# A change to a kernel

A Trainium2 kernel in raw Bass. Each change is traced through the code before it is run; then its result is given, and at the end why.

## The inputs

From the reference program:

~~~python
D_MODEL = 1024
BATCH = 1
SEQ = 512
DEPTH = 2
DEC_BATCH = 1
DEC_SEQ = 256
PAST_LEN = 128
GRID_W = 64
NORM_EPS = 1e-6
GLA_HEADS = 4
GLA_DK = 64
GLA_DV = 128
GLA_RANK = 16
GLA_GATE_NORM = 16.0
GLA_CHUNK = 64
FNET_GROUPS = 4
FNET_GW = 128
ATTN_HEADS = 8
KV_HEADS = 2
HEAD_DIM = 128
ROPE_THETA = 10000.0
Q_BLOCK = 128
FFN_HIDDEN = -(-8 * D_MODEL // (3 * 256)) * 256
AB_IN = 2 * GLA_HEADS * GLA_DK + 2 * GLA_HEADS * GLA_DV + 2 * GLA_RANK + FNET_GROUPS * FNET_GW
AB_OUT = GLA_HEADS * GLA_DV + FNET_GROUPS * FNET_GW
C_IN = (ATTN_HEADS + 2 * KV_HEADS) * HEAD_DIM
kernel_name = 'hybrid_gla_fnet_axial_gqa_encoder'
_drawn_inputs = setup_inputs
def setup_inputs(seed: int = 0) -> dict:
    key = jax.random.key(seed)
    ks = jax.random.split(key, 24)
    ne = (DEPTH + 1) // 2
    no = DEPTH // 2
    f32 = jnp.float32
    def nrm(k, shape, scale):
        return jax.random.normal(k, shape, f32) * scale
    def gain(k, shape):
        return 1.0 + 0.01 * jax.random.normal(k, shape, f32)
    return {
        'x_prompt': nrm(ks[0], (BATCH, SEQ, D_MODEL), 1.0),
        'x_sample': nrm(ks[1], (DEC_BATCH, DEC_SEQ, D_MODEL), 1.0),
        'ab_norm': gain(ks[2], (ne, D_MODEL)),
        'ab_w_in': nrm(ks[3], (ne, D_MODEL, AB_IN), D_MODEL ** -0.5),
        'gla_up_f': nrm(ks[4], (ne, GLA_RANK, GLA_HEADS * GLA_DK), GLA_RANK ** -0.5),
        'gla_bias_f': nrm(ks[5], (ne, GLA_HEADS * GLA_DK), 0.1),
        'gla_up_b': nrm(ks[6], (ne, GLA_RANK, GLA_HEADS * GLA_DK), GLA_RANK ** -0.5),
        'gla_bias_b': nrm(ks[7], (ne, GLA_HEADS * GLA_DK), 0.1),
        'gla_out_norm': gain(ks[8], (ne, GLA_DV)),
        'ab_w_out': nrm(ks[9], (ne, AB_OUT, D_MODEL), AB_OUT ** -0.5),
        'c_norm': gain(ks[10], (no, D_MODEL)),
        'c_w_in': nrm(ks[11], (no, D_MODEL, C_IN), D_MODEL ** -0.5),
        'c_q_norm': gain(ks[12], (no, HEAD_DIM)),
        'c_k_norm': gain(ks[13], (no, HEAD_DIM)),
        'c_w_out': nrm(ks[14], (no, ATTN_HEADS * HEAD_DIM, D_MODEL), (ATTN_HEADS * HEAD_DIM) ** -0.5),
        'ffn_norm': gain(ks[15], (DEPTH, D_MODEL)),
        'ffn_w_gate': nrm(ks[16], (DEPTH, D_MODEL, FFN_HIDDEN), D_MODEL ** -0.5),
        'ffn_w_up': nrm(ks[17], (DEPTH, D_MODEL, FFN_HIDDEN), D_MODEL ** -0.5),
        'ffn_w_down': nrm(ks[18], (DEPTH, FFN_HIDDEN, D_MODEL), FFN_HIDDEN ** -0.5),
    }
def setup_inputs(seed=0):
    import zlib
    import numpy as np
    out = dict(_drawn_inputs(seed))
    spreads = {}
    factors = {'ab_norm': 5.455,
     'gla_bias_f': 4.393,
     'gla_bias_b': 4.549,
     'gla_out_norm': 8.0,
     'c_norm': 8.0,
     'c_q_norm': 23.482,
     'c_k_norm': 8.0,
     'ffn_norm': 5.987}
    for name, (base, spread) in spreads.items():
        noise = np.random.default_rng([zlib.crc32(name.encode()), seed]).standard_normal(out[name].shape)
        drawn = base * np.exp(spread * noise) if base else spread * noise
        out[name] = __import__('jax').numpy.asarray(drawn.astype(out[name].dtype))
    for name, factor in factors.items():
        out[name] = (out[name] * factor).astype(out[name].dtype)
    return out
~~~

## The kernel

This version passes the check below. Parts that the changes do not touch are left out, as marked.

~~~python
from contextlib import ExitStack
import numpy as np
import concourse.bass as bass
import concourse.mybir as mybir
from concourse.alu_op_type import AluOpType as ALU
ACT = mybir.ActivationFunctionType
F32 = mybir.dt.float32
F32R = mybir.dt.float32r
AX = mybir.AxisListType
P = 128
D = 1024
KT = D // P
SEQ, DEC = 512, 256
TOK = SEQ + DEC
TT = TOK // P
HALF = TOK // 2
HT = TT // 2
EPS = 1e-6
HEADS, DK, DV, RANK, CHUNK = 4, 64, 128, 16, 64
NCH = TOK // CHUNK
GATE_NORM = 16.0
FG, FW = 4, 128
AH, KVH, HD = 8, 2, 128
FFN = 2816
FT = FFN // P
CHUNKS = (8, 8, 6)
assert sum(CHUNKS) == FT
ROPE_THETA, GRID_W = 10000.0, 64
SLOT = KT * P
C_Q, C_K, C_V = 0, HEADS * DK, 2 * HEADS * DK
C_R = C_V + HEADS * DV
C_L = C_R + HEADS * DV
C_F = C_L + 2 * RANK
AB_UNITS = ([("l", 0, C_L)] + [("q", j, C_Q + P * j) for j in range(2)] + [("k", j, C_K + P * j) for j in range(2)]
            + [("v", j, C_V + P * j) for j in range(4)] + [("r", j, C_R + P * j) for j in range(4)]
            + [("f", j, C_F + P * j) for j in range(4)])
C_UNITS = ([("k", j, (AH + j) * HD) for j in range(KVH)] + [("v", j, (AH + KVH + j) * HD) for j in range(KVH)]
           + [("q", j, j * HD) for j in range(AH)])
QK = [(n, kind, j) for n, (kind, j, _) in enumerate(C_UNITS) if kind != "v"]
SEGMENTS = [("load", KT), ("ab", len(AB_UNITS)), ("fnet", 6), ("ab_out", KT)]
for _l in range(2):
    if _l:
        SEGMENTS += [("c", len(C_UNITS)), ("c_out", KT)]
    for _c, _t in enumerate(CHUNKS):
        SEGMENTS += [(f"gate_up{_l}{_c}", 2 * _t), (f"down{_l}{_c}", KT)]
SEGMENTS += [("store", KT)]
BASE, _n = {}, 0
for _name, _k in SEGMENTS:
    BASE[_name] = _n
    _n += _k
N_WEIGHTS = BASE["store"] - KT
FNET_END = BASE["ab_out"]
CHAIN = {"ab": 0, "o": 1, "ffn0": 1 + HEADS, "c": 2 + HEADS, "qk": 3 + HEADS, "ffn1": 3 + HEADS + len(QK)}
COL = {"ab": 0, "ffn0": KT, "c": 2 * KT, "ffn1": 3 * KT, "out": 4 * KT, "qn": 4 * KT + 1, "kn": 4 * KT + 2,
       "bias": 4 * KT + 3, "eps": 4 * KT + 7}
N_COL = 4 * KT + 8
SEQS = ((0, SEQ // CHUNK), (SEQ // CHUNK, NCH))
STATES = ([(c, c + 1, c == a) for a, b in SEQS for c in range(a, b - 1)],
          [(c, c - 1, c == b - 1) for a, b in SEQS for c in range(b - 1, a, -1)])
NS = len(STATES[0])
FIRSTS = ({a for a, _ in SEQS}, {b - 1 for _, b in SEQS})
STEPS, ITEMS, LAST_STEP = [], [], []
# ... lines 63 to 68 left out
HEAD_STEPS = len(STEPS) // AH
PLAN = {}
def _put(slot, *event):
    PLAN.setdefault(slot, []).append(event)
UNIT_OF = [n for n, _, _ in QK]
LAG = 3
for _i, (_n, _kind, _j) in enumerate(QK):
    _at = 8 * (_n + 1)
    if _kind == "q":
        for _r in range(HEAD_STEPS):
            _t = _j * HEAD_STEPS + _r
            _put(_at + 11 + _r + LAG, "flip", _t)
            if _t in LAST_STEP:
                _put(_at + 12 + _r + LAG, "values", LAST_STEP.index(_t))
                _put(_at + 13 + _r + LAG, "result", LAST_STEP.index(_t))
for _i, (_n, _kind, _j) in enumerate(QK):
    _at = 8 * (_n + 1)
    if _kind == "q":
        for _r in range(HEAD_STEPS):
            _put(_at + 11 + _r, "scores", _j * HEAD_STEPS + _r)
            _put(_at + 12 + _r, "softmax", _j * HEAD_STEPS + _r)
    _put(_at + 2, "sums", _i)
    _put(_at + (4 if _kind == "q" else 5), "turn", _i, 0)
    _put(_at + (6 if _kind == "q" else 5), "turn", _i, 1)
    _put(_at + 8, "split", _i)
SLOTS = max(PLAN) + 1
def broadcasts(g):
    return g + 1 if g < CHAIN["qk"] + KVH else CHAIN["qk"] + KVH + (g == CHAIN["ffn1"])
def reads(n):
    return n + 1 - max(0, min(n + 1, FNET_END) - BASE["fnet"])
def trunk_kernel(nc, x_prompt, x_sample, ab_w_in, ab_w_out, c_w_in, c_w_out, w_gate, w_up, w_down,
                 columns, up_pad, tables, rope, dft, y_prompt, y_sample):
    ctx = ExitStack()
    with ctx:
        place = [-(-nc.sbuf_base // 32) * 32]
        def at(name, shape, offset, dt=F32):
            return nc.alloc_sbuf_tensor_at(name, [P, *shape], dt, offset=offset)
        def fresh(nbytes):
            place[0] += -(-nbytes // 32) * 32
            return place[0] - -(-nbytes // 32) * 32
        KB3 = TOK * 4
        x = at("x", [KT, TOK], fresh(KT * KB3))
        A = fresh(2 * KT * KB3)
        B = fresh(2 * KT * KB3)
        Dreg = fresh(32768)
        Treg = fresh(6 * KB3)
# ... lines 115 to 132 left out
        pairA = at("pair_a", [KT, 2, TOK], A, F32R)
        pairB = at("pair_b", [KT, 2, TOK], B, F32R)
        T = [at(f"t{j}", [TOK], Treg + j * KB3) for j in range(6)]
# ... lines 136 to 148 left out
        kintok = at("kintok", [2, TT, 2, P], A + 6 * KB3)
        state = at("state", [NCH, 2, P], A + 10 * KB3)
        fpair = at("fpair", [2, 2, TOK], Dreg + 4 * KB3, F32R)
        wave = at("wave", [2, FG, TT, 2 * FW], A, F32R)
        kpair = at("kpair", [KVH, 2, TOK], Dreg, F32R)
        v_c = at("v_c", [TT, KVH * HD], Dreg + 4 * KB3)
        ropes = at("ropes", [2, TOK], Dreg + 6 * KB3)
        probs = [T[5], sumsq, upw]
        probs = [probs[0][:, 0:SEQ], probs[1][:, 0:SEQ], probs[2][:, :, :].rearrange("p a b -> p (a b)")]
        probsT = at("probs_t", [4, SEQ], Dreg + 8 * KB3)
        unit_ps = ctx.enter_context(nc.psum_tensor("unit_ps", [P, 2, 2, 512], F32))
        misc_ps = ctx.enter_context(nc.psum_tensor("misc_ps", [P, 4, 512], F32))
        def ups(n):
            return unit_ps[:, n % 2, :, 0:HALF]
        def two(ap):
            return ap.rearrange("p (a b) -> p a b", a=2)
        def sem(name):
            return ctx.enter_context(nc.semaphore(name))
        x_landed = [sem(f"x_landed{j}") for j in range(2)]
# ... lines 168 to 199 left out
        pT_done, pT_read, pv_done, pv_hi, pv_lo = (sem("pT_done"), sem("pT_read"), sem("pv_done"), sem("pv_hi"),
                                                   sem("pv_lo"))
        y_stored = sem("y_stored")
        def flip_bank(j):
            return misc_ps[:, 2, :] if j % 2 == 0 else unit_ps[:, 1, 0, :]
        values_bank = unit_ps[:, 1, 1, :]
        def wave_product(eng, i):
            if i < FG * HT - 1:
                eng.wait_ge(wave_done, i + 1)
            else:
                eng.wait_ge(unit_done, BASE["fnet"] + 1)
        def token_product(eng, part, g):
            if g < FG - 1:
                eng.wait_ge(y_done, (FG - 1) * part + g + 1)
            else:
                eng.wait_ge(unit_done, BASE["fnet"] + 5 + part)
        block = ctx.enter_context(nc.Block())
        @block.sync
        def _(sp):
            sp.dma_start(x_tok[:, 0:SEQ // P, :], x_prompt.rearrange("(m p) d -> p m d", p=P)).then_inc(x_landed[0], 16)
            sp.dma_start(x_tok[:, SEQ // P:, :], x_sample.rearrange("(m p) d -> p m d", p=P)).then_inc(x_landed[1], 16)
            def weights(w, src, kt, slot=None):
                s = w % 2 if slot is None else slot
                if slot is not None or w >= 2:
                    sp.wait_ge(lo_split, w - 1)
                sp.dma_start(raw[:, s, 0:kt, :], src.rearrange("(k p) n -> p k n", p=P)).then_inc(weights_landed[s], 16)
            def columns_of(w0, mat, count, kt):
                with sp.Fori(0, count // 2) as i:
                    for s in range(2):
                        weights(w0 + s + 2 * i, mat[:, bass.ds((2 * i + s) * P, P)], kt, slot=(w0 + s) % 2)
            for n, (_, _, c) in enumerate(AB_UNITS):
                weights(n, ab_w_in[:, c:c + P], KT)
            for j in range(6):
                w = BASE["fnet"] - KT + j
                sp.wait_ge(lo_split, w - 1)
                sp.dma_start(raw[:, w % 2, :, :], dft[j].rearrange("p (k n) -> p k n", k=KT)).then_inc(
                    weights_landed[w % 2], 16)
            columns_of(BASE["ab_out"] - KT, ab_w_out, KT, KT)
            for layer in range(2):
                if layer:
                    for n, (_, _, c) in enumerate(C_UNITS):
                        weights(BASE["c"] - KT + n, c_w_in[:, c:c + P], KT)
                    columns_of(BASE["c_out"] - KT, c_w_out, KT, KT)
                first = 0
                for c, tiles in enumerate(CHUNKS):
                    w0 = BASE[f"gate_up{layer}{c}"] - KT
                    with sp.Fori(0, tiles) as i:
                        for s, mat in enumerate((w_gate, w_up)):
                            weights(w0 + s + 2 * i, mat[layer][:, bass.ds((first + i) * P, P)], KT, slot=(w0 + s) % 2)
                    columns_of(BASE[f"down{layer}{c}"] - KT, w_down[layer][first * P:(first + tiles) * P, :], KT, tiles)
                    first += tiles
            for n in range(KT):
                sp.wait_ge(unit_read, reads(BASE["store"] + n))
                sl = slice(n * P, (n + 1) * P)
                sp.dma_start(y_prompt[:, sl].rearrange("(m p) d -> p m d", p=P),
                             y_tok[:, 0:SEQ // P, sl]).then_inc(y_stored, 16)
                sp.dma_start(y_sample[:, sl].rearrange("(m p) d -> p m d", p=P),
                             y_tok[:, SEQ // P:, sl]).then_inc(y_stored, 16)
            sp.wait_ge(y_stored, 32 * KT)
        @block.tensor
        def _(pe):
            def product3(out, w_hi, w_lo, m_hi, m_lo, start, stop):
                pe.matmul(out, w_hi, m_hi, start=start, stop=False)
                pe.matmul(out, w_hi, m_lo, start=False, stop=False)
                return pe.matmul(out, w_lo, m_hi, start=False, stop=stop)
            def linear(n, slot, pair, kt, waits, middle=None):
                pe.wait_ge(lo_split, n - KT + 1)
                pe.wait_ge(unit_read, waits[2])
                pe.wait_ge(waits[0], waits[1] - 1)
                for k in range(kt):
                    if k == kt - 1:
                        pe.wait_ge(waits[0], waits[1])
                    for h in range(2):
                        last = product3(unit_ps[:, slot, h, 0:HALF], whi[:, slot, k, :], wlo[:, slot, k, :],
                                        pair[:, k, 0, h * HALF:(h + 1) * HALF], pair[:, k, 1, h * HALF:(h + 1) * HALF],
                                        k == 0, k == kt - 1)
                last.then_inc(unit_done, 1)
            def linear_tokens(n, pair, waits):
                slot = n % 2
                pe.wait_ge(lo_split, n - KT + 1)
                pe.wait_ge(unit_read, waits[2])
                pe.wait_ge(waits[0], waits[1])
                for m in range(TT):
                    out = unit_ps[:, slot, m // HT, (m % HT) * P:(m % HT + 1) * P]
                    for k in range(KT):
                        last = product3(out, pair[:, k, 0, m * P:(m + 1) * P], pair[:, k, 1, m * P:(m + 1) * P],
                                        whi[:, slot, k, :], wlo[:, slot, k, :], k == 0, k == KT - 1)
                last.then_inc(unit_done, 1)
            def column_sums(g, squares):
                for m in range(TT):
                    last = pe.matmul(misc_ps[:, 0, 2 * m:2 * m + 2], squares[:, m * P:(m + 1) * P], ones[:, :],
                                     start=True, stop=True)
                last.then_inc(colsum_done, 1)
            def broadcast(g):
                pe.wait_ge(inv_done, g + 1)
                if g:
                    pe.wait_ge(bc_read, broadcasts(g) - 1)
                for m in range(TT):
                    last = pe.matmul(misc_ps[:, 1 + m // HT, (m % HT) * P:(m % HT + 1) * P],
                                     inv[:, g % 2, m:m + 1].to_broadcast([P, P]), ident, start=True, stop=True)
                last.then_inc(bc_done, 1)
            def trunk_norm(g, r):
                pe.wait_ge(sq_summed, KT * (r + 1))
                column_sums(g, sumsq)
                broadcast(g)
# ... lines 305 to 308 left out
            for n in range(KT):
                if n >= 2:
                    pe.wait_ge(unit_read, reads(n - 2))
                for m in range(TT):
                    last = pe.transpose(unit_ps[:, n % 2, m // HT, (m % HT) * P:(m % HT + 1) * P],
                                        x_tok[:, m, n * P:(n + 1) * P], ident)
                last.then_inc(unit_done, 1)
            for j, (kind, _, _) in enumerate(AB_UNITS):
                n = BASE["ab"] + j
                waits = (h_lo, KT, reads(n - 2))
                if kind == "v":
                    linear_tokens(n, pairA, waits)
                else:
                    linear(n, n % 2, pairA, KT, waits)
                if j == 0:
                    trunk_norm(CHAIN["ab"], 0)
# ... lines 325 to 360 left out
                def scores(m):
                    if d or m:
                        pe.wait_ge(att_masked, TT * d + m)
                    for h in range(HEADS):
                        last = pe.matmul(misc_ps[:, 2, h * P:(h + 1) * P], kin[:, h // 2, m * P:(m + 1) * P],
                                         qpad[:, h, m * P:(m + 1) * P], start=True, stop=True)
                    last.then_inc(att_done, 1)
# ... lines 368 to 434 left out
            last.then_inc(unit_done, 1)
            def out_projection(seg, pair, ready, count, kt):
                n0 = BASE[seg]
                with pe.Fori(0, KT // 2) as i:
                    for s in range(2):
                        linear(n0 + s + 2 * i, (n0 + s) % 2, pair, kt, (ready, count, reads(n0 + s - 2) + 2 * i))
            def ffn(layer, g, r, pair, acts):
                done = FT * layer
                for c, tiles in enumerate(CHUNKS):
                    n0 = BASE[f"gate_up{layer}{c}"]
                    def gate_up(i, between=None):
                        for s in range(2):
                            linear(n0 + s + 2 * i, (n0 + s) % 2, pair, KT,
                                   (h_lo, KT * (r + 1), reads(n0 + s - 2) + 2 * i))
                            if s == 0 and between:
                                between()
                    gate_up(0, (lambda: trunk_norm(g, r)) if c == 0 else None)
                    with pe.Fori(1, tiles) as i:
                        gate_up(i)
                    done += tiles
                    out_projection(f"down{layer}{c}", acts, act_lo, done, tiles)
            out_projection("ab_out", pairB, mixed_lo, HEADS + 2 * FG, KT)
            ffn(0, CHAIN["ffn0"], 1, pairA, pairB)
            def head_sums(i):
                pe.wait_ge(qk_sq, i + 1)
                bank = 3 if QK[i][1] == "q" else 0
                if i:
                    pe.wait_ge(rot_read, 2 * i)
                for m in range(TT):
                    last = pe.matmul(misc_ps[:, bank, 2 * m:2 * m + 2], T[1][:, m * P:(m + 1) * P], ones[:, :],
                                     start=True, stop=True)
                last.then_inc(colsum_done, 1)
            def turn(i, half):
                pe.wait_ge(qk_gain, i + 1)
                pe.wait_ge(root_done, CHAIN["qk"] + i + 1)
                if QK[i][1] == "q" and half:
                    pe.wait_ge(rot_read, 2 * i + 1)
                bank = 0 if QK[i][1] == "k" and half else 3
                pe.matmul(misc_ps[:, bank, 0:HALF], rot, T[2 + i % 2][:, half * HALF:(half + 1) * HALF],
                          start=True, stop=True).then_inc(rot_done, 1)
            def attention_scores(j):
                _, h, s0, ln, qt = STEPS[j]
                pe.wait_ge(qk_lo, KVH + h + 1)
                if j >= 2:
                    pe.wait_ge(s_exp, j - 1)
                q = slice(s0 + qt * P, s0 + (qt + 1) * P)
                kv = h // (AH // KVH)
                last = product3(misc_ps[:, j % 2, 0:ln], pairB[:, h, 0, q], pairB[:, h, 1, q],
                                kpair[:, kv, 0, s0:s0 + ln], kpair[:, kv, 1, s0:s0 + ln], True, True)
                last.then_inc(s_done, 1)
            def flip(j):
                ln = STEPS[j][3]
                pe.wait_ge(s_norm, j + 1)
                if j >= 2:
                    pe.wait_ge(pT_read, j - 1)
                for m in range(ln // P):
                    last = pe.transpose(flip_bank(j)[:, m * P:(m + 1) * P], probs[j % 3][:, m * P:(m + 1) * P], ident)
                last.then_inc(pT_done, 1)
            def values(a):
                h, s0, ln = ITEMS[a]
                kv = h // (AH // KVH)
                pe.wait_ge(pT_read, LAST_STEP[a] + 1)
                if a:
                    pe.wait_ge(pv_lo, a)
                for m in range(ln // P):
                    last = pe.matmul(values_bank[:, 0:ln], v_c[:, s0 // P + m, kv * HD:(kv + 1) * HD],
                                     probsT[:, m, 0:ln], start=m == 0, stop=m == ln // P - 1)
                last.then_inc(pv_done, 1)
            def between(slot):
                for what, i, *half in PLAN.get(slot, ()):
                    if what == "sums":
                        head_sums(i)
                    elif what == "turn":
                        if QK[i][1] == "k" and not half[0]:
                            broadcast(CHAIN["qk"] + i)
                        turn(i, *half)
                    elif what == "scores":
                        attention_scores(i)
                    elif what == "flip":
                        flip(i)
                    elif what == "values":
                        values(i)
            pe.wait_ge(unit_read, reads(BASE["c"] - 1))
            for j, (kind, _, _) in enumerate(C_UNITS):
                n = BASE["c"] + j
                pe.wait_ge(lo_split, n - KT + 1)
                for slot in range(8):
# ... lines 522 to 524 left out
                    if j and slot == 4:
                        pe.wait_ge(unit_read, reads(n - 1))
                    if kind == "v":
                        for q in range(6 * slot, 6 * slot + 6):
                            m, k = q // KT, q % KT
                            last = product3(unit_ps[:, 0, half, (m % HT) * P:(m % HT + 1) * P],
                                            pairA[:, k, 0, m * P:(m + 1) * P], pairA[:, k, 1, m * P:(m + 1) * P],
                                            whi[:, n % 2, k, :], wlo[:, n % 2, k, :], k == 0, k == KT - 1)
                    else:
                        for k in (2 * (slot % 4), 2 * (slot % 4) + 1):
                            if j == 0:
                                pe.wait_ge(h_lo, 2 * KT + k + 1)
                            tokens = slice(half * HALF, (half + 1) * HALF)
                            last = product3(unit_ps[:, 0, half, 0:HALF], whi[:, n % 2, k, :], wlo[:, n % 2, k, :],
                                            pairA[:, k, 0, tokens], pairA[:, k, 1, tokens], k == 0, k == KT - 1)
                    if slot % 4 == 3:
                        last.then_inc(unit_done if half else half_done, 1)
                    if j == 0 and slot == 4:
                        trunk_norm(CHAIN["c"], 2)
                    between(8 * j + slot)
            for slot in range(8 * len(C_UNITS), SLOTS):
                between(slot)
            pe.wait_ge(pv_lo, len(ITEMS))
            out_projection("c_out", pairB, pv_lo, len(ITEMS), KT)
            ffn(1, CHAIN["ffn1"], 3, pairA, pairB)
            for f in range(KT):
                n = BASE["store"] + f
                pe.wait_ge(unit_read, max(reads(n - 2), reads(BASE["store"] - KT + f)))
                for m in range(TT):
                    last = pe.transpose(unit_ps[:, n % 2, m // HT, (m % HT) * P:(m % HT + 1) * P],
                                        x[:, f, m * P:(m + 1) * P], ident)
                last.then_inc(unit_done, 1)
        @block.scalar
        def _(act):
# ... lines 559 to 561 left out
            def split_hi(w, slot=None, turn=None):
                s = w % 2 if slot is None else slot
                act.wait_ge(weights_landed[s], 16 * ((w // 2 if turn is None else turn) + 1))
                if slot is not None or w >= 2:
                    act.wait_ge(unit_done, w - 2 + KT + 1)
                act.activation(whi[:, s, :, :], raw[:, s, :, :], ACT.Copy).then_inc(hi_split, 1)
            def ahead(n):
                if n - KT + 2 < N_WEIGHTS:
                    split_hi(n - KT + 2)
            def ahead_loop(n0, s, i):
                w = n0 - KT + 2 + s
                split_hi(w + 2 * i, slot=w % 2, turn=w // 2 + i)
            def finish(f, n_read, r, gain, pair, tile):
                if not isinstance(f, int) or f:
                    act.wait_ge(sq_summed, f)
                act.wait_ge(unit_read, n_read)
                act.activation(pair[:, tile, 0, :], x[:, tile, :], ACT.Copy,
                               scale=cols[:, bass.ds(COL[gain] + tile, 1)] if not isinstance(tile, int)
                               else cols[:, COL[gain] + tile:COL[gain] + tile + 1]).then_inc(h_hi, 1)
                act.activation(T[2][:, :], x[:, tile, :], ACT.Square).then_inc(sq_ready, 1)
            def root_of(g, width):
                act.wait_ge(colsum_done, g + 1)
                act.activation(root[:, g % 2, :], misc_ps[:, 0, 0:2 * TT:2], ACT.Sqrt, scale=1.0 / width,
                               bias=cols[:, COL["eps"]:COL["eps"] + 1]).then_inc(root_done, 1)
# ... lines 586 to 591 left out
            for j, (kind, k, _) in enumerate(AB_UNITS):
# ... lines 593 to 605 left out
                if kind == "r":
                    act.wait_ge(unit_read, reads(n))
                    act.activation(r_ab[:, k, :], r_ab[:, k, :], ACT.Silu).then_inc(r_silu, 1)
            act.wait_ge(pad_zeroed, 4)
# ... lines 610 to 629 left out
            def head_squares(h):
                act.wait_ge(o_read, 2 * TT)
                if h >= 2:
                    act.wait_ge(colsum_done, CHAIN["o"] + h - 1)
                act.activation(T[2 + h % 2][:, :], o_ab[:, h, :], ACT.Square).then_inc(osq_ready, 1)
                root_of(CHAIN["o"] + h, DV)
            head_squares(0)
            for h in range(HEADS):
                if h + 1 < HEADS:
                    head_squares(h + 1)
                act.wait_ge(o_gated, h + 1)
                act.activation(pairB[:, h, 0, :], T[4][:, :], ACT.Copy).then_inc(mixed_hi, 1)
            def group_hi(g):
                if g >= 2:
                    act.wait_ge(wave_done, HT * (g - 1))
                act.activation(fpair[:, g % 2, 0, :], f_ab[:, g, :], ACT.Copy).then_inc(f_hi, 1)
# ... lines 646 to 656 left out
            for part, (s0, ln) in enumerate(((0, SEQ), (SEQ, DEC))):
                if part:
                    ahead(BASE["fnet"] + 5)
                for g in range(FG):
                    token_product(act, part, g)
                    act.activation(pairB[:, HEADS + g, 0, s0:s0 + ln], misc_ps[:, g, 0:ln], ACT.Copy).then_inc(mixed_hi, 1)
            def out_projection(seg, r=None, gain=None, pair=None):
                n0 = BASE[seg]
                if seg == "down12":
                    for s in range(KT - 2):
                        ahead(n0 + s)
                    return
                with act.Fori(0, KT // 2) as i:
                    for s in range(2):
                        ahead_loop(n0, s, i)
                        if r is not None:
                            finish(KT * r + s + 2 * i, reads(n0 + s) + 2 * i, r, gain, pair, s + 2 * i)
            def ffn(layer, g, acts, nxt):
                root_of(g, D)
                done = FT * layer
                for c, tiles in enumerate(CHUNKS):
                    n0 = BASE[f"gate_up{layer}{c}"]
                    with act.Fori(0, tiles) as i:
                        ahead_loop(n0, 0, i)
                        act.wait_ge(unit_read, reads(n0) + 2 * i)
                        act.activation(T[0][:, :], T[0][:, :], ACT.Silu).then_inc(silu_done, 1)
                        ahead_loop(n0, 1, i)
                        act.wait_ge(prod_done, done + 1 + i)
                        act.activation(acts[:, i, 0, :], T[1][:, :], ACT.Copy).then_inc(act_hi, 1)
                    done += tiles
                    out_projection(f"down{layer}{c}", *(nxt if c == 2 and nxt else ()))
            out_projection("ab_out", 1, "ffn0", pairA)
            ffn(0, CHAIN["ffn0"], pairB, (2, "c", pairA))
            def head_evacuate(i, n):
                if i:
                    act.wait_ge(qk_sum, i)
                act.activation(T[1][:, :], T[0][:, :], ACT.Square).then_inc(qk_sq, 1)
                if i >= 2:
                    act.wait_ge(rot_done, 2 * (i - 1))
                    act.wait_ge(qk_cos, i - 1)
                col = COL["qn" if QK[i][1] == "q" else "kn"]
                act.activation(T[2 + i % 2][:, :], T[0][:, :], ACT.Copy, scale=cols[:, col:col + 1]).then_inc(qk_gain, 1)
            def head_root(i):
                g = CHAIN["qk"] + i
                bank = 3 if QK[i][1] == "q" else 0
                act.wait_ge(colsum_done, g + 1)
                act.wait_ge(inv_done, g - 1)
                act.activation(root[:, g % 2, :], misc_ps[:, bank, 0:2 * TT:2], ACT.Sqrt, scale=1.0 / HD,
                               bias=cols[:, COL["eps"]:COL["eps"] + 1]).then_inc(root_done, 1)
            def head_hi(i):
                if QK[i][1] == "k":
                    act.wait_ge(bc_read, broadcasts(CHAIN["qk"] + i))
                else:
                    act.wait_ge(qk_sum, i + 1)
                pair = kpair[:, QK[i][2]] if QK[i][1] == "k" else pairB[:, QK[i][2]]
                act.activation(pair[:, 0, :], T[4][:, :], ACT.Copy).then_inc(qk_hi, 1)
            def exponentials(j):
                _, h, s0, ln, qt = STEPS[j]
                act.wait_ge(s_neg, j + 1)
                if j >= 3:
                    act.wait_ge(pT_done, j - 2)
                act.activation(probs[j % 3][:, 0:ln], misc_ps[:, j % 2, 0:ln], ACT.Exp,
                               scale=q_scale[:, h, s0 // P + qt:s0 // P + qt + 1], bias=negmax[:, j % 2, 1:2],
                               accum_out=expsum[:, j % 2, 0:1]).then_inc(s_exp, 1)
            def flipped(j):
                a, _, _, ln, qt = STEPS[j]
                act.wait_ge(pT_done, j + 1)
                if a:
                    act.wait_ge(pv_done, a)
                act.activation(probsT[:, 0:ln // P, qt * P:(qt + 1) * P],
                               flip_bank(j)[:, 0:ln].rearrange("p (m q) -> p m q", q=P), ACT.Copy).then_inc(pT_read, 1)
            def result_hi(a):
                h, s0, ln = ITEMS[a]
                act.wait_ge(pv_done, a + 1)
                act.activation(pairB[:, h, 0, s0:s0 + ln], values_bank[:, 0:ln], ACT.Copy).then_inc(pv_hi, 1)
            root_of(CHAIN["c"], D)
            for slot in range(SLOTS):
                j = slot // 8 - 1
                if slot % 8 == 0 and 0 <= j < len(C_UNITS):
                    ahead(BASE["c"] + j)
                    if j in UNIT_OF:
                        act.wait_ge(unit_read, reads(BASE["c"] + j))
                        head_evacuate(UNIT_OF.index(j), BASE["c"] + j)
                for what, i, *half in PLAN.get(slot, ()):
# ... lines 741 to 753 left out
        def _(dve):
            def split_lo(w, slot=None):
                s = w % 2 if slot is None else slot
                dve.wait_ge(hi_split, w + 1)
                dve.tensor_tensor(wlo[:, s, :, :], raw[:, s, :, :], whi[:, s, :, :].bitcast(F32), ALU.subtract).then_inc(
                    lo_split, 1)
            def ahead(n):
                if n - KT + 2 < N_WEIGHTS:
                    split_lo(n - KT + 2)
            def ahead_loop(n0, s, i):
                w = n0 - KT + 2 + s
                split_lo(w + 2 * i, slot=w % 2)
            def gain_lo(f, gain, pair, tile):
                dve.wait_ge(h_hi, f + 1)
                col = (cols[:, COL[gain] + tile:COL[gain] + tile + 1] if isinstance(tile, int)
                       else cols[:, bass.ds(COL[gain] + tile, 1)])
                dve.scalar_tensor_tensor(pair[:, tile, 1, :], x[:, tile, :], col, pair[:, tile, 0, :].bitcast(F32),
                                         ALU.mult, ALU.subtract).then_inc(h_lo, 1)
            def inverse(g):
                dve.wait_ge(root_done, g + 1)
                if g >= 2:
                    dve.wait_ge(bc_done, broadcasts(g - 2))
                dve.reciprocal(inv[:, g % 2, :], root[:, g % 2, :]).then_inc(inv_done, 1)
            def trunk_norm(g):
                inverse(g)
                dve.wait_ge(inv_done, g + 1)
                dve.tensor_copy(inv_tok[:, :], inv[:, g % 2, :]).then_inc(inv_copied, 1)
                dve.wait_ge(bc_done, broadcasts(g))
                dve.tensor_copy(rstd[:, :, :], misc_ps[:, 1:3, 0:HALF]).then_inc(bc_read, 1)
                dve.wait_ge(bc_read, broadcasts(g))
            def token_major(n, out):
                for h in range(2):
                    last = dve.tensor_tensor(out[:, h * HT:(h + 1) * HT, :],
                                             unit_ps[:, n % 2, h, 0:HALF].rearrange("p (m e) -> p m e", m=HT),
                                             inv_tok[:, h * HT:(h + 1) * HT].unsqueeze(2).to_broadcast([P, HT, P]), ALU.mult)
                last.then_inc(unit_read, 1)
            dve.memset(ones[:, :], 1.0).then_inc(const_ready, 1)
            dve.memset(reset[:, :, :], 1.0).then_inc(reset_ready, 1)
            dve.wait_ge(reset_ready, 1)
            dve.memset(reset[:, 0, 0:TOK:CHUNK], 0.0).then_inc(reset_ready, 1)
            dve.memset(reset[:, 1, CHUNK - 1:TOK:CHUNK], 0.0).then_inc(reset_ready, 1)
            split_lo(0)
            split_lo(1)
# ... lines 797 to 861 left out
                def masked(m):
                    dve.wait_ge(att_done, TT * d + m + 1)
                    if d or m >= 2:
                        dve.wait_ge(o_done, TT * d + m - 1 if m else TT * d)
                    dve.tensor_tensor(T[m % 2][:, 0:HEADS * P].rearrange("p (h i) -> p h i", h=HEADS),
                                      misc_ps[:, 2, :].rearrange("p (h i) -> p h i", h=HEADS),
                                      mask[:, d, :].unsqueeze(1).to_broadcast([P, HEADS, P]), ALU.mult).then_inc(att_masked, 1)
# ... lines 869 to 883 left out
            for h in range(HEADS):
# ... lines 885 to 888 left out
                if h:
                    dve.wait_ge(o_gated, h)
                dve.tensor_tensor(two(T[5][:, :]), two(o_ab[:, h, :]), misc_ps[:, 1:3, 0:HALF], ALU.mult).then_inc(bc_read, 1)
                dve.wait_ge(bc_read, g + 1)
                if h:
# ... lines 894 to 896 left out
                dve.wait_ge(mixed_hi, h + 1)
                dve.tensor_tensor(pairB[:, h, 1, :], T[4][:, :], pairB[:, h, 0, :].bitcast(F32), ALU.subtract).then_inc(mixed_lo, 1)
            def group_lo(g):
                dve.wait_ge(f_hi, g + 1)
                dve.tensor_tensor(fpair[:, g % 2, 1, :], f_ab[:, g, :], fpair[:, g % 2, 0, :].bitcast(F32),
                                  ALU.subtract).then_inc(f_lo, 1)
# ... lines 903 to 913 left out
            for part, (s0, ln) in enumerate(((0, SEQ), (SEQ, DEC))):
                if part:
                    ahead(BASE["fnet"] + 5)
                for g in range(FG):
                    dve.wait_ge(mixed_hi, HEADS + FG * part + g + 1)
                    dve.tensor_tensor(pairB[:, HEADS + g, 1, s0:s0 + ln], misc_ps[:, g, 0:ln],
                                      pairB[:, HEADS + g, 0, s0:s0 + ln].bitcast(F32), ALU.subtract).then_inc(mixed_lo, 1)
            def out_projection(seg, r=None, gain=None, pair=None):
                n0 = BASE[seg]
                dve.wait_ge(unit_read, reads(n0 - 1))
                def add(n, slot, tile):
                    dve.wait_ge(unit_done, n + 1)
                    dve.tensor_tensor(two(x[:, tile, :]), unit_ps[:, slot, :, 0:HALF], two(x[:, tile, :]),
                                      ALU.add).then_inc(unit_read, 1)
                if seg == "down12":
                    for s in range(KT):
                        add(n0 + s, (n0 + s) % 2, s)
                        ahead(n0 + s)
                    return
                with dve.Fori(0, KT // 2) as i:
                    for s in range(2):
                        add(n0 + s + 2 * i, (n0 + s) % 2, s + 2 * i)
                        ahead_loop(n0, s, i)
                        if r is not None:
                            gain_lo(KT * r + s + 2 * i, gain, pair, s + 2 * i)
            def ffn(layer, g, nxt):
                trunk_norm(g)
                done = FT * layer
                for c, tiles in enumerate(CHUNKS):
                    n0 = BASE[f"gate_up{layer}{c}"]
                    def gate_up(i, earlier=True):
                        dve.wait_ge(unit_done, n0 + 1 + 2 * i)
                        if earlier:
                            dve.wait_ge(prod_done, done + i)
                        dve.tensor_tensor(two(T[0][:, :]), ups(n0), rstd[:, :, :], ALU.mult).then_inc(unit_read, 1)
                        ahead_loop(n0, 0, i)
                        dve.wait_ge(unit_done, n0 + 2 + 2 * i)
                        if earlier:
                            dve.wait_ge(act_lo, done + i)
                        dve.tensor_tensor(two(T[1][:, :]), ups(n0 + 1), rstd[:, :, :], ALU.mult).then_inc(unit_read, 1)
                        ahead_loop(n0, 1, i)
                    gate_up(0, done > 0)
                    with dve.Fori(1, tiles) as i:
                        gate_up(i)
                    done += tiles
                    out_projection(f"down{layer}{c}", *(nxt if c == 2 and nxt else ()))
            out_projection("ab_out", 1, "ffn0", pairA)
            ffn(0, CHAIN["ffn0"], (2, "c", pairA))
            def evacuate_half(j, half):
                n, (kind, k, _) = BASE["c"] + j, C_UNITS[j]
                ps = unit_ps[:, 0, half, 0:HALF]
                dve.wait_ge(unit_done if half else half_done, n + 1 if half else j + 1)
                if kind == "v":
                    tiles = slice(half * HT, (half + 1) * HT)
                    done = dve.tensor_tensor(v_c[:, tiles, k * HD:(k + 1) * HD], ps.rearrange("p (m e) -> p m e", m=HT),
                                             inv_tok[:, tiles].unsqueeze(2).to_broadcast([P, HT, P]), ALU.mult)
                else:
                    if not half and UNIT_OF.index(j):
                        dve.wait_ge(qk_gain, UNIT_OF.index(j))
                    done = dve.tensor_tensor(T[0][:, half * HALF:(half + 1) * HALF], ps, rstd[:, half, :], ALU.mult)
                done.then_inc(unit_read if half else half_read, 1)
            def head_inverse(i):
                g = CHAIN["qk"] + i
                if QK[i][1] == "k":
                    inverse(g)
                    return
                dve.wait_ge(root_done, g + 1)
                dve.reciprocal(q_scale[:, QK[i][2], :], root[:, g % 2, :]).then_inc(inv_done, 1)
                dve.wait_ge(inv_done, g + 1)
                dve.tensor_scalar(q_scale[:, QK[i][2], :], q_scale[:, QK[i][2], :], HD ** -0.5, None,
                                  ALU.mult).then_inc(q_scaled, 1)
            def turned(i, half):
                tokens = slice(half * HALF, (half + 1) * HALF)
                bank = 0 if QK[i][1] == "k" and half else 3
                dve.wait_ge(rot_done, 2 * i + half + 1)
                dve.tensor_tensor(T[1][:, tokens], misc_ps[:, bank, 0:HALF], ropes[:, 1, tokens], ALU.mult).then_inc(rot_read, 1)
                if QK[i][1] == "k" and half:
                    dve.wait_ge(qk_sum, i + 1)
                    dve.wait_ge(bc_done, broadcasts(CHAIN["qk"] + i))
                    dve.tensor_tensor(two(T[4][:, :]), two(T[4][:, :]), misc_ps[:, 1:3, 0:HALF], ALU.mult).then_inc(bc_read, 1)
            def largest(j):
                _, h, s0, ln, qt = STEPS[j]
                dve.wait_ge(s_done, j + 1)
                if j >= 2:
                    dve.wait_ge(s_exp, j - 1)
                dve.reduce_max(negmax[:, j % 2, 0:1], misc_ps[:, j % 2, 0:ln], AX.X).then_inc(s_max, 1)
                dve.wait_ge(s_max, j + 1)
                dve.tensor_scalar(negmax[:, j % 2, 1:2], negmax[:, j % 2, 0:1],
                                  q_scale[:, h, s0 // P + qt:s0 // P + qt + 1], -1.0, ALU.mult, ALU.mult).then_inc(s_neg, 1)
            def normalized(j):
                ln = STEPS[j][3]
                dve.wait_ge(s_exp, j + 1)
                dve.reciprocal(expsum[:, j % 2, 1:2], expsum[:, j % 2, 0:1]).then_inc(s_inv, 1)
                dve.wait_ge(s_inv, j + 1)
                dve.tensor_scalar(probs[j % 3][:, 0:ln], probs[j % 3][:, 0:ln], expsum[:, j % 2, 1:2], None,
                                  ALU.mult).then_inc(s_norm, 1)
            def result_lo(a):
                h, s0, ln = ITEMS[a]
                dve.wait_ge(pv_hi, a + 1)
                dve.tensor_tensor(pairB[:, h, 1, s0:s0 + ln], values_bank[:, 0:ln],
                                  pairB[:, h, 0, s0:s0 + ln].bitcast(F32), ALU.subtract).then_inc(pv_lo, 1)
            trunk_norm(CHAIN["c"])
            dve.wait_ge(rope_landed, 16)
# ... lines 1017 to 1044 left out
        def _(pool):
            def sum_squares(f):
                pool.wait_ge(sq_ready, f + 1)
                pool.tensor_tensor(sumsq[:, :], sumsq[:, :], T[2][:, :], ALU.add).then_inc(sq_summed, 1)
            def squares(r, g_last):
                if g_last is not None:
                    pool.wait_ge(colsum_done, g_last + 1)
                pool.memset(sumsq[:, :], 0.0).then_inc(sum_zeroed, 1)
                pool.wait_ge(sum_zeroed, r + 1)
                if r == 0:
                    for f in range(KT):
                        if f:
                            pool.wait_ge(sq_summed, f)
                        sum_squares(f)
                    return
                with pool.Fori(0, KT) as i:
                    pool.wait_ge(sq_summed, KT * r + i)
                    sum_squares(KT * r + i)
# ... lines 1063 to 1073 left out
            def ffn(layer):
                done = FT * layer
                for c, tiles in enumerate(CHUNKS):
                    n0 = BASE[f"gate_up{layer}{c}"]
                    with pool.Fori(0, tiles) as i:
                        pool.wait_ge(silu_done, done + 1 + i)
                        pool.wait_ge(unit_read, reads(n0 + 1) + 2 * i)
                        pool.tensor_tensor(T[1][:, :], T[0][:, :], T[1][:, :], ALU.mult).then_inc(prod_done, 1)
                        pool.wait_ge(act_hi, done + 1 + i)
                        pool.tensor_tensor(pairB[:, i, 1, :], T[1][:, :], pairB[:, i, 0, :].bitcast(F32),
                                           ALU.subtract).then_inc(act_lo, 1)
                    done += tiles
# ... lines 1086 to 1091 left out
            for i, (_, kind, k) in enumerate(QK):
                pair = kpair[:, k] if kind == "k" else pairB[:, k]
                pool.wait_ge(qk_gain, i + 1)
                if i:
                    pool.wait_ge(qk_lo, i)
                pool.tensor_tensor(T[4][:, :], T[2 + i % 2][:, :], ropes[:, 0, :], ALU.mult).then_inc(qk_cos, 1)
                pool.wait_ge(qk_cos, i + 1)
                pool.wait_ge(rot_read, 2 * i + 2)
                pool.tensor_tensor(T[4][:, :], T[4][:, :], T[1][:, :], ALU.add).then_inc(qk_sum, 1)
                pool.wait_ge(qk_hi, i + 1)
                pool.tensor_tensor(pair[:, 1, :], T[4][:, :], pair[:, 0, :].bitcast(F32), ALU.subtract).then_inc(qk_lo, 1)
            pool.wait_ge(pT_done, len(STEPS))
            squares(3, CHAIN["c"])
            ffn(1)
def _tables():
    ident = np.eye(P)
    i = np.arange(P)
    same = (i[:, None] // CHUNK) == (i[None, :] // CHUNK)
    forward = same & (i[:, None] <= i[None, :])
    backward = same & (i[:, None] >= i[None, :])
    rot = np.zeros((P, P))
    q = HD // 4
    for half in (0, HD // 2):
        for k in range(q):
            rot[half + q + k, half + k] = -1.0
            rot[half + k, half + q + k] = 1.0
    return np.concatenate([ident, forward, backward, rot], axis=1).astype(np.float32)
def _rope():
    half = HD // 2
    inv = (np.float32(ROPE_THETA) ** (-np.arange(0, half, 2, dtype=np.float32) / np.float32(half))).astype(np.float32)
    t = np.concatenate([np.arange(SEQ), np.arange(DEC)])
    out = []
    for fn in (np.cos, np.sin):
        rows = []
        for d in range(HD):
            pos = (t // GRID_W if d < half else t % GRID_W).astype(np.float32)
            rows.append(fn(pos * inv[d % (half // 2)]))
        out.append(np.stack(rows))
    return np.concatenate(out, axis=1).astype(np.float32)
def _dft():
    def cs(n):
        k = np.outer(np.arange(n), np.arange(n)) % n
        return np.cos(2 * np.pi * k / n), np.sin(2 * np.pi * k / n)
# ... lines 1135 to 1144 left out
def kernel(x_prompt, x_sample, ab_norm, ab_w_in, gla_up_f, gla_bias_f, gla_up_b, gla_bias_b, gla_out_norm, ab_w_out,
# ... lines 1146 to 1148 left out
    def tiles(v):
        return np.asarray(v).reshape(-1, P).T
# ... lines 1151 to 1167 left out
    args = [nc.dram_tensor(k, v.shape, mybir.dt.from_np(v.dtype), kind="ExternalInput").ap() for k, v in arrays.items()]
    for name, n in (("out_prompt", SEQ), ("out_sample", DEC)):
        args.append(nc.dram_tensor(name, (n, D), F32, kind="ExternalOutput").ap())
# ... lines 1171 to 1174 left out
~~~

## The check

Each version is built for the chip and then run in the instruction-level simulator with its race detector on. The run must end, and the outputs must be finite and agree with the reference within bounds. A version can fail by a data race, a semaphore race, a deadlock, NaN or inf, wrong values, a read of memory that it has not written, or a refusal by the build. The simulator fills memory that was never written with NaN and refuses most reads of bytes that still belong to an earlier tile. The race detector takes semaphore waits and drains, with what follows from them, as order. Queue order serves between TensorE's matmuls and transposes, except in the row-tile case below; on another engine it does not order a compute instruction's write after an earlier compute instruction's read, whatever the distance. It also counts as data races, when nothing orders them, two engines on one PSUM bank and 32-partition quadrant, reads included; two matmuls from different row tiles of one tiling mode into one bank and quadrant; and two Pool instructions in which different Q7 cores both read or both write the same 16 partitions, the cores being counted from each operand's start partition. A wait on an engine's compute instruction covers its earlier compute instructions. Most reads of SBUF or PSUM bytes last written under another tensor's name are refused, padding included.

## Change 1, to the kernel above

~~~diff
--- before.py
+++ after.py
@@ -34,9 +34,10 @@
 AB_UNITS = ([("l", 0, C_L)] + [("q", j, C_Q + P * j) for j in range(2)] + [("k", j, C_K + P * j) for j in range(2)]
             + [("v", j, C_V + P * j) for j in range(4)] + [("r", j, C_R + P * j) for j in range(4)]
             + [("f", j, C_F + P * j) for j in range(4)])
+EARLY_UNITS, EARLY_KT = 3, AH - 2
 C_UNITS = ([("k", j, (AH + j) * HD) for j in range(KVH)] + [("v", j, (AH + KVH + j) * HD) for j in range(KVH)]
-           + [("q", j, j * HD) for j in range(AH)])
-QK = [(n, kind, j) for n, (kind, j, _) in enumerate(C_UNITS) if kind != "v"]
+           + [("q", j, j * HD) for j in range(AH)] + [("o", j, j * P) for j in range(EARLY_UNITS)])
+QK = [(n, kind, j) for n, (kind, j, _) in enumerate(C_UNITS) if kind in "qk"]
 SEGMENTS = [("load", KT), ("ab", len(AB_UNITS)), ("fnet", 6), ("ab_out", KT)]
 for _l in range(2):
     if _l:
@@ -79,8 +80,8 @@
             _t = _j * HEAD_STEPS + _r
             _put(_at + 11 + _r + LAG, "flip", _t)
             if _t in LAST_STEP:
-                _put(_at + 12 + _r + LAG, "values", LAST_STEP.index(_t))
-                _put(_at + 13 + _r + LAG, "result", LAST_STEP.index(_t))
+                _put(_at + 13 + _r + LAG, "values", LAST_STEP.index(_t))
+                _put(_at + 14 + _r + LAG, "result", LAST_STEP.index(_t))
 for _i, (_n, _kind, _j) in enumerate(QK):
     _at = 8 * (_n + 1)
     if _kind == "q":
@@ -155,7 +156,8 @@
         ropes = at("ropes", [2, TOK], Dreg + 6 * KB3)
         probs = [T[5], sumsq, upw]
         probs = [probs[0][:, 0:SEQ], probs[1][:, 0:SEQ], probs[2][:, :, :].rearrange("p a b -> p (a b)")]
-        probsT = at("probs_t", [4, SEQ], Dreg + 8 * KB3)
+        probsT = [at("probs_t", [4, SEQ], Dreg + 8 * KB3),
+                  at("sample_t", [11, TOK], Treg + 5 * KB3)[:, 0:11:10, SEQ:TOK]]
         unit_ps = ctx.enter_context(nc.psum_tensor("unit_ps", [P, 2, 2, 512], F32))
         misc_ps = ctx.enter_context(nc.psum_tensor("misc_ps", [P, 4, 512], F32))
         def ups(n):
@@ -237,9 +239,14 @@
             columns_of(BASE["ab_out"] - KT, ab_w_out, KT, KT)
             for layer in range(2):
                 if layer:
-                    for n, (_, _, c) in enumerate(C_UNITS):
-                        weights(BASE["c"] - KT + n, c_w_in[:, c:c + P], KT)
-                    columns_of(BASE["c_out"] - KT, c_w_out, KT, KT)
+                    for n, (kind, _, c) in enumerate(C_UNITS):
+                        if kind == "o":
+                            weights(BASE["c"] - KT + n, c_w_out[0:EARLY_KT * P, c:c + P], EARLY_KT)
+                        else:
+                            weights(BASE["c"] - KT + n, c_w_in[:, c:c + P], KT)
+                    for n in range(KT):
+                        first = EARLY_KT if n < EARLY_UNITS else 0
+                        weights(BASE["c_out"] - KT + n, c_w_out[first * P:, n * P:(n + 1) * P], KT - first)
                 first = 0
                 for c, tiles in enumerate(CHUNKS):
                     w0 = BASE[f"gate_up{layer}{c}"] - KT
@@ -498,7 +505,7 @@
                     pe.wait_ge(pv_lo, a)
                 for m in range(ln // P):
                     last = pe.matmul(values_bank[:, 0:ln], v_c[:, s0 // P + m, kv * HD:(kv + 1) * HD],
-                                     probsT[:, m, 0:ln], start=m == 0, stop=m == ln // P - 1)
+                                     probsT[a % 2][:, m, 0:ln], start=m == 0, stop=m == ln // P - 1)
                 last.then_inc(pv_done, 1)
             def between(slot):
                 for what, i, *half in PLAN.get(slot, ()):
@@ -531,12 +538,16 @@
                                             pairA[:, k, 0, m * P:(m + 1) * P], pairA[:, k, 1, m * P:(m + 1) * P],
                                             whi[:, n % 2, k, :], wlo[:, n % 2, k, :], k == 0, k == KT - 1)
                     else:
-                        for k in (2 * (slot % 4), 2 * (slot % 4) + 1):
+                        kt = EARLY_KT if kind == "o" else KT
+                        moving = pairB if kind == "o" else pairA
+                        for k in range(kt * (slot % 4) // 4, kt * (slot % 4 + 1) // 4):
+                            if kind == "o":
+                                pe.wait_ge(pv_lo, 2 * (k + 1))
                             if j == 0:
                                 pe.wait_ge(h_lo, 2 * KT + k + 1)
                             tokens = slice(half * HALF, (half + 1) * HALF)
                             last = product3(unit_ps[:, 0, half, 0:HALF], whi[:, n % 2, k, :], wlo[:, n % 2, k, :],
-                                            pairA[:, k, 0, tokens], pairA[:, k, 1, tokens], k == 0, k == KT - 1)
+                                            moving[:, k, 0, tokens], moving[:, k, 1, tokens], k == 0, k == kt - 1)
                     if slot % 4 == 3:
                         last.then_inc(unit_done if half else half_done, 1)
                     if j == 0 and slot == 4:
@@ -545,7 +556,10 @@
             for slot in range(8 * len(C_UNITS), SLOTS):
                 between(slot)
             pe.wait_ge(pv_lo, len(ITEMS))
-            out_projection("c_out", pairB, pv_lo, len(ITEMS), KT)
+            for j in range(KT):
+                n = BASE["c_out"] + j
+                first = EARLY_KT if j < EARLY_UNITS else 0
+                linear(n, n % 2, pairB[:, first:, :, :], KT - first, (pv_lo, len(ITEMS), reads(n - 2)))
             ffn(1, CHAIN["ffn1"], 3, pairA, pairB)
             for f in range(KT):
                 n = BASE["store"] + f
@@ -721,9 +735,9 @@
             def flipped(j):
                 a, _, _, ln, qt = STEPS[j]
                 act.wait_ge(pT_done, j + 1)
-                if a:
-                    act.wait_ge(pv_done, a)
-                act.activation(probsT[:, 0:ln // P, qt * P:(qt + 1) * P],
+                if a >= 2:
+                    act.wait_ge(pv_done, a - 1)
+                act.activation(probsT[a % 2][:, 0:ln // P, qt * P:(qt + 1) * P],
                                flip_bank(j)[:, 0:ln].rearrange("p (m q) -> p m q", q=P), ACT.Copy).then_inc(pT_read, 1)
             def result_hi(a):
                 h, s0, ln = ITEMS[a]
@@ -967,6 +981,9 @@
                     tiles = slice(half * HT, (half + 1) * HT)
                     done = dve.tensor_tensor(v_c[:, tiles, k * HD:(k + 1) * HD], ps.rearrange("p (m e) -> p m e", m=HT),
                                              inv_tok[:, tiles].unsqueeze(2).to_broadcast([P, HT, P]), ALU.mult)
+                elif kind == "o":
+                    done = dve.tensor_tensor(x[:, k, half * HALF:(half + 1) * HALF], ps,
+                                             x[:, k, half * HALF:(half + 1) * HALF], ALU.add)
                 else:
                     if not half and UNIT_OF.index(j):
                         dve.wait_ge(qk_gain, UNIT_OF.index(j))
@@ -1100,7 +1117,7 @@
                 pool.tensor_tensor(T[4][:, :], T[4][:, :], T[1][:, :], ALU.add).then_inc(qk_sum, 1)
                 pool.wait_ge(qk_hi, i + 1)
                 pool.tensor_tensor(pair[:, 1, :], T[4][:, :], pair[:, 0, :].bitcast(F32), ALU.subtract).then_inc(qk_lo, 1)
-            pool.wait_ge(pT_done, len(STEPS))
+            pool.wait_ge(pv_done, len(ITEMS))
             squares(3, CHAIN["c"])
             ffn(1)
 def _tables():
~~~

### Trace

1. Hunks in order.
 - `EARLY_UNITS, EARLY_KT = 3, AH - 2` gives 3 and 6. `C_UNITS` gains three "o" units and goes from 12 to 15. `QK` keeps only q and k.
 - PLAN: "values" moves from +12 to +13 and "result" from +13 to +14. `SLOTS` follows.
 - `probsT` becomes a list: the old `probs_t`, plus rows 0 and 10 of `sample_t` at Treg + 5*KB3, columns 512:768.
 - SP: "o" units load 6 k-tiles of `c_w_out`. The `c_out` loads are unrolled, the first three with 2 k-tiles.
 - PE: `values` reads `probsT[a % 2]`. "o" units stream `pairB`, with `pv_lo` waits. `c_out` is unrolled.
 - ACT: `flipped` writes `probsT[a % 2]` and waits on `pv_done` for a - 1.
 - DVE: an "o" half adds PSUM into `x`.
 - Pool: waits on `pv_done` in place of `pT_done`.

2. Numbering. Segments: load 0, ab 8 (17 units), fnet 25, ab_out 31, gate_up00 39, down00 55, gate_up01 63, down01 79, gate_up02 87, down02 99, c 107. With 15 units `c_out` starts at 122, where it was 119. `QK` keeps 10 entries, because `kind in "qk"` excludes "v" and "o". CHAIN therefore stays the same.

3. `sample_t`. A step is one 128-query tile of (a, h, s0, ln, qt), and a head has a prompt item of 4 tiles and a sample item of 2, so six steps. The `pv_lo` counts and `a % 2` treat odd items as sample. The definitions (lines 63 to 68) are left out, but the code using `ITEMS`, `LAST_STEP` and `HEAD_STEPS` fits this layout. For odd a, ln = 256 uses two rows of 256 columns, which matches `[:, 0:11:10, SEQ:TOK]`. Row 0 is columns 512:768 of `T[5]`, while `probs[0]` uses columns 0:512, so those are disjoint. Row 10 begins at Treg + 15*KB3, in a region whose allocation is left out. The changed Pool wait before `squares` suggests the tail of `sumsq`, but this is not settled by printed lines.

4. Is a buffer of `probsT` overwritten before its reader is done? `flipped` for item a writes buffer a % 2, last read by `values(a - 2)`, which raises `pv_done` to a - 1. `act.wait_ge(pv_done, a - 1)` closes it. For a = 0 and 1 nothing was read earlier.

5. Weights. An "o" load fills `raw[:, s, 0:6, :]`, and the split still handles all 8 k-tiles. Tiles 6 and 7 hold older `c_w_in` bytes under the same name, finite and never multiplied for these units. For `c_out` units 0 to 2, `pairB[:, 6:, :, :]` with kt = 2 pairs tiles 6 and 7 with `whi` k = 0, 1, and SP loads rows 768 onward into those. The sums are complete: 6 + 2 tiles.

6. The "o" matmuls in PE order. Unit j = 12 (n = 119) occupies global slots 96 to 103. `range(kt * (slot % 4) // 4, kt * (slot % 4 + 1) // 4)` with kt = 6 gives: slot 96, k = 0; slot 97, k = 1, 2; slot 98, k = 3; slot 99, k = 4, 5. Each is preceded by `pe.wait_ge(pv_lo, 2 * (k + 1))`, so k = 5 at slot 99 needs `pv_lo` at 12.

7. When can `pv_lo` reach 12? `pv_lo` is raised once per item by `result_lo(a)`, after `pv_hi`, which ACT raises after `act.wait_ge(pv_done, a + 1)`. `pv_done` is raised by PE's own `values(a)`. So 12 needs `values(11)`, the sample item of head 5.

8. In which slot does PE issue `values(11)`? Head 5 is "q" unit n = 2 + 2 + 5 = 9, so `_at` = 80. Its last step is _r = 5, and `_at + 13 + _r + LAG` = 80 + 13 + 5 + 3 = 101. The call comes from `between(8*j + slot)`, after that slot's matmuls. The flip of that same step is at 80 + 11 + 5 + 3 = 99, also in `between`, after slot 99's matmuls.

9. Checking neighbouring heads. k = 4 needs `pv_lo` at 10, so `values(9)`: head 4, `_at` = 72, slot 93, issued before 99. k = 3 needs `values(7)` at 85. Those pass. Only k = 5 is ahead of its producer: PE blocks at slot 99 before reaching `between(99)`, which holds the last flip, and before `between(101)`, which holds `values(11)`. Nothing else issues those, since they are TensorE instructions on the same in-order stream. The wait can never be met.

10. Would the left-out lines 522 to 524 alter this? They stand at the top of the slot loop, before the printed matmuls, while the printed `between(8 * j + slot)` stays at the bottom. With six steps per head nothing printed issues slot 101 early. The old +12 would give slot 100, also after 99.

11. Remaining loop ends. The last plan event is head 7's result: `_at` = 96, 96 + 14 + 5 + 3 = 118, so `SLOTS` = 119. Fifteen units span slots 0 to 119. ACT runs `for slot in range(SLOTS)` and handles unit j at slot 8*(j + 1). For j = 14 that is slot 120, outside the range. So `ahead(BASE["c"] + 14)`, the split of w = 121 - 8 + 2 = 115, is not issued by the printed loop. With one `hi_split` fewer, `dve.wait_ge(hi_split, w + 1)` would later starve. A tail in lines 741 to 753 could matter, so this is second evidence, also a hang.

12. Slot reuse at `c_out`. n = 122 uses unit_ps slot 0, but waits `reads(n - 2)` = reads(120), while unit 121 also wrote slot 0. The wait on `pv_lo` 16 does not name unit 121's read; the DVE loop that would order them is left out. `lo_split` 115 comes from unit 120's `ahead`. A possible overwrite of unread PSUM, but it lies after slot 99 in PE order and is never reached.

13. DVE's add into `x`: DVE reads PSUM and `x`, and writes `x`, FP32 on both, one PSUM input. It is legal. The "o" halves come after the hang point.

14. Weighing. The wait at slot 99 for `pv_lo` 12 depends on TensorE's own later instruction at slot 101, on every schedule. The missed unit 14 and the slot 0 reuse come later. The forecast is that PE stops in the first "o" unit, with ACT, DVE and Pool then waiting on it.

Verdict before the run: it deadlocks (chance of passing: 3 in 100).

### Result

The version deadlocked.

~~~text
DeadlockException: Deadlock detected!
simulate(): machine quiescent with 14 timeline(s) still parked — deadlock:
  Core 0: DVE waits for PE, PE waits for DVE.
  The program has branches, so an instruction said to be still to come may never run.
  Core 0: DVE is stuck at I-9389 (EventSemaphore, just before kernel.py:1016): s_done (Sem170) is 36 and must be >= 37. PE I-5136 (Matmult, kernel.py:271) would add 1, but comes 14 instructions after I-5119, where PE is stuck; 11 more instructions would add to it.
  Core 0: PE is stuck at I-5119 (Matmult, kernel.py:269): pv_lo (Sem180) is 10 and must be >= 12. DVE I-9396 (TensorTensor, kernel.py:1030) would add 1, but comes 4 instructions after I-9389, where DVE is stuck; 5 more instructions would add to it.
  Core 0: PL is stuck at I-10111 (TensorTensor, kernel.py:1117): rot_read (Sem165) is 18 and must be >= 20. DVE I-9407 (TensorTensor
~~~

## Trying a fix

Steps 6 to 9 found it: PE's `pv_lo` at 10, needing 12, is the k = 5 wait. DVE's `s_done` 36, needing 37, awaits `scores(36)` in `between(99)`. Five early tiles need only 10. Steps 11 and 12 name two later slips, mended too. The Pool entry is cut.

~~~diff
--- before.py
+++ after.py
@@ -35,5 +35,5 @@
             + [("v", j, C_V + P * j) for j in range(4)] + [("r", j, C_R + P * j) for j in range(4)]
             + [("f", j, C_F + P * j) for j in range(4)])
-EARLY_UNITS, EARLY_KT = 3, AH - 2
+EARLY_UNITS, EARLY_KT = 3, AH - 3
 C_UNITS = ([("k", j, (AH + j) * HD) for j in range(KVH)] + [("v", j, (AH + KVH + j) * HD) for j in range(KVH)]
            + [("q", j, j * HD) for j in range(AH)] + [("o", j, j * P) for j in range(EARLY_UNITS)])
@@ -93,5 +93,5 @@
     _put(_at + (6 if _kind == "q" else 5), "turn", _i, 1)
     _put(_at + 8, "split", _i)
-SLOTS = max(PLAN) + 1
+SLOTS = max(max(PLAN), 8 * len(C_UNITS)) + 1
 def broadcasts(g):
     return g + 1 if g < CHAIN["qk"] + KVH else CHAIN["qk"] + KVH + (g == CHAIN["ffn1"])
@@ -560,5 +560,6 @@
                 n = BASE["c_out"] + j
                 first = EARLY_KT if j < EARLY_UNITS else 0
-                linear(n, n % 2, pairB[:, first:, :, :], KT - first, (pv_lo, len(ITEMS), reads(n - 2)))
+                linear(n, n % 2, pairB[:, first:, :, :], KT - first,
+                       (pv_lo, len(ITEMS), reads(max(n - 2, BASE["c_out"] - 1))))
             ffn(1, CHAIN["ffn1"], 3, pairA, pairB)
             for f in range(KT):
~~~

Slot 99 now ends at k = 4, whose count of 10 the failed run had reached; every slot keeps a tile, and the later units add the other three. `SLOTS` becomes 121, so unit 14 gets slot 120, and unit 122 waits for unit 121's read of the same banks. The DVE loop, likely over `SLOTS` too, and the place of `sample_t` row 10 rest on left-out lines; these are the main risks. Chance of passing: 80 in 100.

The patched version passed the check.

The run confirms that the patched version passes the check; it was not run on a chip. The patch cures the fault: slot 99 now asks for `pv_lo` 10, which `values(9)` at slot 93 leads to. It gives up one early k-tile in each "o" unit, three in all, and the wait that it tightens guards banks that unit 122 overwrites. The hunks for `SLOTS` and `reads` were not run alone, so neither is proven; the forecast's view of the DVE loop and `sample_t` is a guess at left-out lines.

## Why change 1 failed

The deciding rule comes from the code and the message: a wait may not depend on a later instruction of the same stream. Before the change `c_out` came after all slots, behind `pe.wait_ge(pv_lo, len(ITEMS))`, so every `values` had been issued by then. A chip would hang as well (not run): the Trainium skill's hang-debugging page names unsatisfiable semaphore waits as a cause of hangs.

The trace in hindsight. The forecast was right. Steps 6 to 9 decided it and hold; step 7 could have added `values(10)`, planned at slot 99 and also behind that slot's matmuls. Step 3 rested on left-out layout lines; steps 10 to 12 noted the left-out lines that they rest on.

The failing run settles neither step 11's missing split nor step 12's doubt, since PE stopped first. The patched version removes both: `SLOTS` is 121, so slot 120 is visited, and unit 122 waits for reads(121). Whether either would fail by itself was not run.

To carry over. When work is moved earlier in any engine's software-pipelined stream, compute the slot of each new wait and the slot at which the same stream issues the instructions that the awaited count depends on, directly or through other engines, including which comes first within a slot.
